# Decoder layer: attention plus state-space mixer, then top-4 mixture of experts

A Trainium2 kernel in raw Bass, and a series of changes to it. Each change is traced through the code, then its result is given.

The layer runs as five hand-synchronized engine programs, ordered only by semaphores. Weights arrive in slabs in `raw`; ACT writes the high part to `w_hi`, DVE the rest to `w_lo`, and PE multiplies both from a ring of three. In the expert loop each tile handles up to 64 tokens of one expert as six units of two slabs: four gate-up units and two down units, alternating between the two banks of `pt`. Units 0 to 3 are read by `clamp` and turned through `pa` into `actT`; units 4 and 5 are copied into `d_parts`, which the next `combine` adds into `pu`. `unit_read` rises six times per tile, `at_lo` four times and `d_hi` twice; in the passing kernel they start at 6, 4 and 2, and the waits carry those offsets.

## The inputs

The reference program's inputs, by name, type and shape:

~~~text
x: float32 [1, 256, 1024]
ln1_w: float32 [1, 1024]
w_in: float32 [1, 1024, 10272]
gate_b: float32 [1, 2, 1024]
q_norm_w: float32 [1, 64]
k_norm_w: float32 [1, 64]
conv_w: float32 [1, 4, 3072]
conv_b: float32 [1, 3072]
dt_bias: float32 [1, 32]
a_log: float32 [1, 32]
d_skip: float32 [1, 32]
ssd_norm_w: float32 [1, 2048]
w_o_attn: float32 [1, 1024, 1024]
w_o_ssd: float32 [1, 2048, 1024]
w_out: float32 [1, 1024, 1024]
ln2_w: float32 [1, 1024]
w_router: float32 [1, 1024, 32]
b_router: float32 [1, 32]
w_gate_up: float32 [1, 32, 1024, 2048]
b_gate_up: float32 [1, 32, 2048]
w_down: float32 [1, 32, 1024, 1024]
b_down: float32 [1, 32, 1024]
~~~

## The kernel

This version passes the check below. Parts that the changes do not touch are left out, as marked.

~~~python
from contextlib import ExitStack
import concourse.bass as bass
from concourse import mybir
F32 = mybir.dt.float32
F32R = mybir.dt.float32r
I32 = mybir.dt.int32
U32 = mybir.dt.uint32
ALU = mybir.AluOpType
ACT = mybir.ActivationFunctionType
AX = mybir.AxisListType
P = 128
T = 256
NT = T // P
D = 1024
KD = D // P
HEADS, HD = 16, 64
INNER = 2048
SH, SP_ = 32, 64
G, HG = 4, 8
NC_ = 2
EXPERTS, TOPK = 32, 4
FF = 1024
EPS = 1e-6
COL_V, COL_Z, COL_XBC, COL_DT, COL_G = 2048, 3072, 5120, 8192, 8224
ROWS = 64
OVER = T * TOPK // ROWS
TABLE = EXPERTS + OVER + 1
N = 512
RAW, RING = 4, 3
SLABS = 12
SCALE = HD ** -0.5
MASKED = -1e30
LIMIT, ALPHA = 7.0, 1.702
PRODUCTS = (
# ... lines 35 to 41 left out
INDEX = {pr: n for n, pr in enumerate(PRODUCTS)}
SLABS_OF = [4 if kind == "wos" else 2 for kind, _ in PRODUCTS]
FIRST_SLAB = [sum(SLABS_OF[:n]) for n in range(len(PRODUCTS))]
MIXER_SLABS = sum(SLABS_OF)
READ_BY_ACT = [kind in ("v", "z") for kind, _ in PRODUCTS]
TURNS = {}
TURN_SPLIT = []
def _turns(name, count, split):
    TURNS[name] = len(TURN_SPLIT)
    TURN_SPLIT.extend([split] * count)
# ... lines 52 to 64 left out
CROWS, IOTA, WSMALL = 10496, 10624, 10752
XS, BT, CT, BTOK, CBM, EE, XDT, XDEC, XSD = 0, 4096, 5120, 6144, 6656, 7680, 9728, 10240, 10752
SILU, CONV = EE, EE + 512
SZ, ZSQ, GN = 4096, 5120, 6144
H2, LN2, N2SQ = 0, 2048, 3072
HALF, SUM, GM, UC, SIG, T1, ACTV = 3072, 3584, 4096, 4352, 4608, 4864, 5120
ROUTE, BRAW, BDOWN = 5376, 7168, 9216
OVT = 5376
WORK = 11264
def decoder_layer(nc, x, ln1_w, w_in, gate_b, q_norm_w, k_norm_w, conv_w, conv_b, dt_bias, a_log,
# ... lines 75 to 78 left out
    def slab_source(n, s):
        kind, j = PRODUCTS[n]
        w, col = {
            "q": (w_in, N * j), "k": (w_in, 1024 + N * j), "v": (w_in, COL_V + N * j),
            "ga": (w_in, COL_G + N * j), "gs": (w_in, COL_G + D + N * j),
            "xbc": (w_in, COL_XBC + N * j), "z": (w_in, COL_Z + N * j),
            "woa": (w_o_attn, N * j), "wos": (w_o_ssd, N * j), "wout": (w_out, N * j),
        }[kind]
        return w[0, 4 * P * s:4 * P * (s + 1), col:col + N].rearrange("(k p) n -> p k n", p=P)
    def expert_slab_source(e, s):
        w, u = (w_gate_up, s // 2) if s < 8 else (w_down, s // 2 - 4)
        rows = w[0, bass.ds(e, 1), 4 * P * (s % 2):4 * P * (s % 2 + 1), N * u:N * (u + 1)]
        return rows.rearrange("a (k p) n -> p (a k) n", p=P)
    with ExitStack() as ctx:
        def sb(name, shape, dt=F32):
            return ctx.enter_context(nc.sbuf_tensor(name, shape, dt))
        def sem(name):
            return ctx.enter_context(nc.semaphore(name))
# ... lines 97 to 120 left out
        pu = ctx.enter_context(nc.psum_tensor("pu", [P, 4, N], F32))
        pt = ctx.enter_context(nc.psum_tensor("pt", [P, 2, N], F32))
        pa = ctx.enter_context(nc.psum_tensor("pa", [P, N], F32))
        pb = ctx.enter_context(nc.psum_tensor("pb", [P, N], F32))
# ... lines 125 to 212 left out
        gather_out = sem("gather_out")
        gather_read = sem("gather_read")
        ptab_out = sem("ptab_out")
        ptab_ready = sem("ptab_ready")
        grow_ready = sem("grow_ready")
        unit_out = sem("unit_out")
        unit_read = sem("unit_read")
        half_ready = sem("half_ready")
        gm_ready = sem("gm_ready")
        sig_ready = sem("sig_ready")
        act_ready = sem("act_ready")
        at_out = sem("at_out")
        turn_start = sem("turn_start")
        at_hi = sem("at_hi")
        at_lo = sem("at_lo")
        d_hi = sem("d_hi")
        combined = sem("combined")
        final = sem("final")
        over_tables = sem("over_tables")
        over_step = sem("over_step")
        block = ctx.enter_context(nc.Block())
        def w(at, n, *shape):
            v = work[:, at:at + n]
            return v.rearrange("p (a b) -> p a b", a=shape[0]) if shape else v
        hT = [part_a[:, i, :].rearrange("p (k t) -> p k t", k=KD) for i in range(2)]
        h2s = [part_a[:, i, :].rearrange("p (t d) -> p t d", t=NT) for i in range(2)]
        oT = [part_b[:, 2048 * i:2048 * (i + 1)].rearrange("p (k t) -> p k t", k=KD) for i in range(2)]
        yT = [part_b[:, 4096 * i:4096 * (i + 1)].rearrange("p (k t) -> p k t", k=2 * KD) for i in range(2)]
        conv_rows = w(CROWS, P)
        w_small = w(WSMALL, KD * SH, KD)
        qT = w(QT, 2048, KD)
# ... lines 244 to 269 left out
        HORNER = [1.0 / (2 * k + 1) for k in range(8, -1, -1)]
# ... lines 271 to 280 left out
            def expert(i, e):
                for s in range(SLABS):
                    sp.wait_ge(lo_ready, i * SLABS + (MIXER_SLABS + s - RAW + 1))
                    sp.dma_start(raw[:, s % RAW, :, :], expert_slab_source(e, s)).then_inc(raw_in[s % RAW], 16)
# ... lines 285 to 297 left out
        def _(pool):
            pool.dma_start(w(LN1, D), ln1_w.partition_broadcast(P).rearrange("p a d -> p (a d)")).then_inc(ln_in, 16)
            pool.dma_start(conv_rows[0:96, :], conv_w[0].rearrange("j (c q) -> (j c) q", q=P)).then_inc(params_in, 16)
            pool.dma_start(conv_rows[96:120, :], conv_b[0].rearrange("(c q) -> c q", q=P)).then_inc(params_in, 16)
            for j, src in enumerate((dt_bias, a_log, d_skip)):
                pool.dma_start(head_row[:, j, :], src.partition_broadcast(P).rearrange("p a d -> p (a d)")).then_inc(params_in, 16)
# ... lines 304 to 307 left out
            def link(ins):
                step[0] += 1
                ins.then_inc(pool_step, 1)
                pool.wait_ge(pool_step, step[0])
            pool.memset(ones[:, :], 1.0).then_inc(consts, 1)
            pool.memset(eps[:, :], EPS).then_inc(consts, 1)
            pool.memset(zero[:, :], 0.0).then_inc(consts, 1)
            link(pool.memset(mask[:, :], 0.0))
            link(pool.memset(esel[:, :], 0.0))
            link(pool.memset(ident[:, :], 1.0))
            pool.wait_ge(consts, 3)
            pool.affine_select(out=upper[:, :], in_=ones[:, :], compare_op=ALU.is_ge, fill=0.0, base=0,
                               pattern=[[1, P]], channel_multiplier=-1).then_inc(consts, 1)
            pool.affine_select(out=ident[:, :], in_=ones[:, :], compare_op=ALU.is_equal, fill=0.0, base=0,
                               pattern=[[1, P]], channel_multiplier=-1).then_inc(consts, 1)
            for at in (0, 2 * P):
                pool.affine_select(out=mask[:, at:at + P], in_=mask[:, at:at + P], compare_op=ALU.is_ge,
                                   fill=MASKED, base=0, pattern=[[-1, P]], channel_multiplier=1).then_inc(consts, 1)
            link(pool.iota(iota_i[:, :], pattern=[[0, 2], [1, ROWS]], base=0, channel_multiplier=0))
            link(pool.tensor_copy(iota_r[:, :], iota_i[:, :]))
# ... lines 328 to 331 left out
            link(pool.tensor_tensor(pmod[:, 0:1], pmod[:, 0:1], pmod[:, 1:2], ALU.add))
            pool.tensor_scalar(esel[:, 0:EXPERTS], iota_e[0:64, :], pmod[0:64, 0:1], None, ALU.is_equal).then_inc(consts, 1)
            def load_row(n):
                if n >= 2:
                    pool.wait_ge(row_used, n - 1)
                if n < 4:
                    src = gate_b[0, n // 2:n // 2 + 1, N * (n % 2):N * (n % 2 + 1)]
                else:
                    src = ssd_norm_w[0:1, N * (n - 4):N * (n - 3)]
                pool.dma_start(row[:, n % 2, :], src.partition_broadcast(P).rearrange("p a n -> p (a n)")).then_inc(row_in[n % 2], 16)
# ... lines 342 to 344 left out
            for n in range(NC_ * G):
                c, g = divmod(n, G)
                src = xs[:, c, N * g:N * (g + 1)].rearrange("p (h q) -> p h q", h=HG)
                def heads(a):
                    return a.rearrange("p (h a) -> p h a", a=1).broadcast_to([P, HG, SP_])
# ... lines 350 to 357 left out
                else:
                    pool.nop().then_inc(xdt_ready, 1)
                pool.tensor_tensor(w(XSD, N, HG), src, heads(head_row[:, 2, HG * g:HG * (g + 1)]), ALU.mult).then_inc(xdt_ready, 1)
            pool.wait_ge(y_ready, NC_ * G)
# ... lines 362 to 374 left out
        def _(pe):
            def split_products(dst, stat_parts, move_parts, first, last):
                passes = [(0, 0), (0, 1), (1, 0)]
                for q, (a, b) in enumerate(passes):
                    last_mm = pe.matmul(dst, stat_parts[a], move_parts[b], start=first and q == 0, stop=last and q == 2)
                return last_mm
            def product(n):
# ... lines 382 to 390 left out
                for s in range(SLABS_OF[n]):
                    g = FIRST_SLAB[n] + s
                    pe.wait_ge(lo_ready, g + 1)
                    for t in range(4 if kind == "xbc" else NT):
                        for kk in range(4):
                            k = 4 * s + kk
                            if kind == "xbc":
                                dst = pu[:, base + t // 2, T * (t % 2):T * (t % 2 + 1)]
                                cols = slice(P * t, P * (t + 1))
                                for q, (a, b) in enumerate([(0, 0), (0, 1), (1, 0)]):
                                    mm = pe.matmul(dst, (w_hi, w_lo)[a][:, g % RING, kk, cols], hT[b][:, k, :],
                                                   start=k == 0 and q == 0 and t % 2 == 0, stop=k == k_tiles - 1 and q == 2,
                                                   skip_group_check=t % 2 == 1)
                            else:
                                mm = split_products(pu[:, base + t, :], [m[:, k, P * t:P * (t + 1)] for m in moving],
                                                    [w_hi[:, g % RING, kk, :], w_lo[:, g % RING, kk, :]],
                                                    k == 0, k == k_tiles - 1)
                    mm.then_inc(slab_used, 1)
                pe.wait_ge(slab_used, FIRST_SLAB[n] + SLABS_OF[n])
                pe.nop().then_inc(prod_out, 1)
            def turn(n, blocks):
                if n >= 2:
                    pe.wait_ge(turn_hi, n - 1)
                    if TURN_SPLIT[n - 2]:
                        pe.wait_ge(turn_lo, sum(TURN_SPLIT[:n - 1]))
                for q, b in enumerate(blocks):
                    mm = pe.transpose(pt[:, n % 2, P * q:P * (q + 1)], b, ident[:, :])
                mm.then_inc(turn_out, 1)
            def turns_of_tokens(first, src, count):
                for r in range(count):
                    turn(first + r, [src(t, 2 * r + m) for m in range(2) for t in range(NT)])
            pe.wait_ge(consts, 8)
            pe.wait_ge(h_ready, 2)
            h = w(QN, 2048, NT)
            turns_of_tokens(TURNS["h"], lambda t, k: h[:, t, P * k:P * (k + 1)], 4)
            pe.wait_ge(params_in, 16 * 7)
            pe.transpose(pa[:, 0:120], conv_rows[0:120, :], ident[0:120, 0:120]).then_inc(conv_out, 1)
            pe.wait_ge(turn_lo, 4)
            pe.wait_ge(small_split, 1)
            for t in range(NT):
                for k in range(KD):
                    for q in range(4):
                        mm = pe.matmul(pb[:, SH * t:SH * (t + 1)], hT[q // 2][:, k, P * t:P * (t + 1)],
                                       (small_hi, small_lo)[q % 2][:, k, :], start=k == 0 and q == 0, stop=k == KD - 1 and q == 3)
            mm.then_inc(dt_out, 1)
            def qk_turns(n):
                kind, j = PRODUCTS[n]
                pe.wait_ge(qk_ready, n + 1)
                qn = w(QN, 1024, NT)
                turns_of_tokens(TURNS[(kind, j)], lambda t, m: qn[:, t, P * m:P * (m + 1)], 2)
# ... lines 441 to 443 left out
            pe.wait_ge(adt_ready, 1)
            pe.matmul(pb[:, 256:320], upper[:, :], dtb[:, 8, :], start=True, stop=True)
            pe.matmul(pb[:, 320:352], ones[:, :], dtb[:, 8, 0:SH], start=True, stop=True).then_inc(cs_out, 1)
            product(2)
            qk_turns(1)
# ... lines 449 to 453 left out
            def scores(hd):
                m, r = divmod(hd, 2)
                if hd == 0:
                    pe.wait_ge(turn_hi, TURNS[("k", 1)] + 2)
                    pe.wait_ge(decay_ready, 1)
                if hd >= 2:
                    pe.wait_ge(scores_read, hd - 1)
                rows = slice(HD * r, HD * (r + 1))
                pe.matmul(pt[:, hd % 2, 0:P], qT[rows, m, 0:P], kT[rows, m, 0:P], start=True, stop=True)
                pe.matmul(pt[:, hd % 2, P:3 * P], qT[rows, m, P:T], kT[rows, m, :], start=True, stop=True).then_inc(scores_out, 1)
            def turn_probs(hd):
                pe.wait_ge(probs_ready, hd + 1)
                if hd >= 1:
                    pe.wait_ge(pt_ready, hd)
                pr = w(PROBS + 3 * P * (hd % 4), 3 * P)
                for q in range(3):
                    mm = pe.transpose(pa[:, P * q:P * (q + 1)], pr[:, P * (0, 1, 2)[q]:P * (q + 1)], ident[:, :])
                mm.then_inc(probs_turned, 1)
            def values(hd):
# ... lines 473 to 482 left out
                pe.matmul(pb[rows, P:T], v_sb[:, 0, cols], p_t[:, P:2 * P], start=True, stop=False)
                pe.matmul(pb[rows, P:T], v_sb[:, 1, cols], p_t[:, 2 * P:3 * P], start=False, stop=True).then_inc(pv_out, 1)
            for hd in range(HEADS + 3):
                if hd < HEADS:
# ... lines 487 to 532 left out
            for n in range(NC_ * G):
# ... lines 534 to 544 left out
                if c == 0:
                    mm.then_inc(y_out, 1)
                    if g >= 1:
                        pe.wait_ge(state_ready, g)
                    pe.matmul(pb[:, :], b_tok[:, g, :], w(XDEC, N), start=True, stop=True).then_inc(state_out, 1)
                else:
                    pe.wait_ge(state_ready, G)
                    pe.matmul(pb[:, :], cT[:, g, P:T], state[:, g, :], start=True, stop=True).then_inc(y_out, 1)
                if n == 1 or n == 4:
                    if n == 1:
                        pe.wait_ge(o_lo, HEADS // 2)
                    product(INDEX[("woa", n // 4)])
            def z_turns(g):
                pe.wait_ge(yn_ready, 2 * g + 2)
                gn = w(GN, 1024, NT)
                turns_of_tokens(TURNS[("z", g)], lambda t, m: gn[:, t, P * m:P * (m + 1)], 2)
# ... lines 561 to 578 left out
            for t in range(NT):
                for k in range(KD):
                    for q in range(4):
                        mm = pe.matmul(pb[:, EXPERTS * t:EXPERTS * (t + 1)], oT[q // 2][:, k, P * t:P * (t + 1)],
                                       (small_hi, small_lo)[q % 2][:, k, :], start=k == 0 and q == 0, stop=k == KD - 1 and q == 3)
            mm.then_inc(logits_out, 1)
            pe.wait_ge(chosen, 1)
            m_sel = w(ROUTE, 64, NT)
            strict = w(ROUTE + 512, P)
            pe.matmul(pb[:, 64:96], strict, m_sel[:, 0, :], start=True, stop=True)
            pe.matmul(pb[:, 96:128], strict, m_sel[:, 1, :], start=True, stop=False)
            pe.matmul(pb[:, 96:128], ones[:, :], m_sel[:, 0, :], start=False, stop=True)
            for t in range(NT):
                pe.matmul(pb[:, 128:160], ones[:, :], m_sel[:, t, :], start=t == 0, stop=t == NT - 1)
            for t in range(NT):
                mm = pe.transpose(pa[0:EXPERTS, P * t:P * (t + 1)], gate[:, t, 0:EXPERTS], ident[:, :])
            mm.then_inc(rank_out, 1)
            pe.wait_ge(weights_tc, 1)
# ... lines 597 to 601 left out
            mm.then_inc(acc_open, 1)
            def gather(half, before):
                before()
                for kk in range(4):
                    k = 4 * half + kk
                    for part in range(2):
                        for t in range(NT):
                            mm = pe.matmul(pb[:, P * kk + ROWS * part:P * kk + ROWS * (part + 1)],
                                           h2s[part][:, t, P * k:P * (k + 1)], p_tr[:, t, 0:ROWS],
                                           start=t == 0, stop=t == NT - 1)
                mm.then_inc(gather_out, 1)
            def combine(i):
                pe.wait_ge(unit_read, i * 6 + 6)
                pe.wait_ge(d_hi, i * 2 + 2)
                for t in range(NT):
                    for hf in range(2):
                        for part in range(2):
                            mm = pe.matmul(pu[:, 2 * t + hf, :], p_rt[:, P * t:P * (t + 1)],
                                           d_parts[part][:, N * hf:N * (hf + 1)], start=False, stop=True,
                                           skip_group_check=True)
                mm.then_inc(combined, 1)
            def tile(i, shift):
                def unit_slab(v, s, operand, first, last):
                    g = 2 * v + s
                    slot_ = (MIXER_SLABS + g) % RING
                    pe.wait_ge(lo_ready, i * SLABS + (MIXER_SLABS + g + 1))
                    for kk in range(4):
                        for part, ring in enumerate((w_hi, w_lo)):
                            mm = pe.matmul(pt[:, v % 2, :], operand[:, 4 * s + kk, :], ring[:, slot_, kk, :],
                                           start=first and s == 0 and kk == 0 and part == 0,
                                           stop=last and s == 1 and kk == 3 and part == 1)
                    mm.then_inc(slab_used, 1)
                def done(v):
                    pe.wait_ge(slab_used, i * SLABS + (MIXER_SLABS + 2 * v + 2))
                    pe.nop().then_inc(unit_out, 1)
                def gate_up(v):
                    if v < 2:
                        pe.wait_ge(unit_read, i * 6 + 6)
                    else:
                        pe.wait_ge(unit_read, i * 6 + (v + 5))
                    if v == 0:
                        pe.wait_ge(bsel_ready, i + (1 + shift))
                        pe.wait_ge(gather_read, i * 2 + (2 + 2 * shift))
                    pe.matmul(pt[:, v % 2, :], b_sel, b_gu[:, N * v:N * (v + 1)], start=True, stop=False)
                    for s in range(2):
                        unit_slab(v, s, xeT, False, True)
                    done(v)
                def turn_act(j):
                    pe.wait_ge(act_ready, i * 4 + (j + 1))
                    pe.wait_ge(at_lo, i * 4 + (j + 4))
                    pe.nop().then_inc(turn_start, 1)
                    act = work[0:ROWS, ACTV:ACTV + 256]
                    for m in range(2):
                        mm = pe.transpose(pa[:, ROWS * (2 * j + m):ROWS * (2 * j + m + 1)], act[:, P * m:P * (m + 1)],
                                          ident[0:ROWS, 0:ROWS])
                    mm.then_inc(at_out, 1)
                gate_up(0)
                combine(i)
                for t in range(NT):
                    pe.transpose(pb[:, P * t:P * (t + 1)], p_tr[:, t, :].bitcast(F32), ident[:, :])
                for t in range(NT):
                    mm = pe.matmul(pb[0:ROWS, T:T + 1], p_tr[:, t, 0:ROWS].bitcast(F32), gate[:, t, bass.ds(i, 1)],
                                   start=t == 0, stop=t == NT - 1)
                mm.then_inc(ptab_out, 1)
                for v in range(1, 4):
                    gate_up(v)
                    turn_act(v - 1)
                def before_a():
                    pe.wait_ge(p_ready, i + (2 + shift))
                    pe.wait_ge(ptab_ready, i + 1)
                    pe.wait_ge(grow_ready, i + 1)
                gather(0, before_a)
                pe.wait_ge(unit_read, i * 6 + 9)
                pe.wait_ge(at_lo, i * 4 + 6)
                unit_slab(4, 0, actT, True, True)
                gather(1, lambda: pe.wait_ge(gather_read, i * 2 + (3 + 2 * shift)))
                turn_act(3)
                pe.wait_ge(at_lo, i * 4 + 8)
                unit_slab(4, 1, actT, True, True)
                done(4)
                pe.wait_ge(unit_read, i * 6 + 10)
                for s in range(2):
                    unit_slab(5, s, actT, True, True)
                done(5)
            pe.wait_ge(bias_split, 1)
            pe.wait_ge(tables, 3)
            gather(0, lambda: pe.wait_ge(p_ready, 1))
            gather(1, lambda: pe.wait_ge(gather_read, 1))
            with pe.Fori(0, EXPERTS) as i:
                tile(i, 0)
            n_over = pe.value_load(over_i[0:1, 0:1], min_val=0, max_val=OVER)
            with pe.If(n_over > 0):
                gather(0, lambda: (pe.wait_ge(p_ready, EXPERTS + 2), pe.wait_ge(gather_read, 2 * EXPERTS + 2)))
# ... lines 695 to 699 left out
        def _(act):
            step = [0]
            def link(ins):
                step[0] += 1
                ins.then_inc(act_step, 1)
                act.wait_ge(act_step, step[0])
            def hi(g):
                act.wait_ge(raw_in[g % RAW], 16 * (g // RAW + 1))
                if g >= RING:
                    act.wait_ge(slab_used, g - RING + 1)
                act.activation(w_hi[:, g % RING, :, :], raw[:, g % RAW, :, :], ACT.Copy).then_inc(hi_ready, 1)
            def split(n, slabs=None):
                for s in slabs or range(SLABS_OF[n]):
                    hi(FIRST_SLAB[n] + s)
            def turned(n, dst, shape=None):
                act.wait_ge(turn_out, n + 1)
                src = pt[:, n % 2, :]
                act.activation(dst, src.rearrange("p (a b) -> p a b", a=shape) if shape else src, ACT.Copy).then_inc(turn_hi, 1)
            def norm(at, src, out_stat, done_before):
                junk = w(at, 2048, NT)
                for t in range(NT):
                    act.activation(junk[:, t, :], src[:, t, :], ACT.Square, accum_out=stat[:, out_stat + t:out_stat + t + 1]).then_inc(squares, 1)
                act.wait_ge(squares, done_before + 2)
                act.activation(stat[:, out_stat + 2:out_stat + 4], stat[:, out_stat:out_stat + 2], ACT.Sqrt,
                               bias=eps[:, 0:1], scale=1.0 / D).then_inc(root, 1)
            act.wait_ge(consts, 3)
            act.wait_ge(x_in, 16)
            norm(QN, resid, 0, 0)
# ... lines 728 to 742 left out
            def qk_turned(n):
                kind, j = PRODUCTS[n]
                dst = qT if kind == "q" else kT
                for r in range(2):
                    turned(TURNS[(kind, j)] + r, dst[:, 4 * j + 2 * r:4 * j + 2 * r + 2, :], 2)
# ... lines 748 to 752 left out
            qk_turned(0)
            act.wait_ge(conv_out, 1)
            act.activation(conv_col[:, :], pa[:, 0:120], ACT.Copy).then_inc(conv_cols, 1)
            act.wait_ge(decay_ready, 1)
            act.activation(dtb[:, 10, 0:SH], dtb[:, 5, SH:2 * SH], ACT.Exp).then_inc(dt_exp, 1)
# ... lines 758 to 762 left out
            for j in range(2):
# ... lines 764 to 768 left out
                act.wait_ge(read_act, j + 1)
                act.nop().then_inc(v_ready, 1)
                if j == 0:
                    qk_turned(3)
            def exps(hd):
                act.wait_ge(max_ready, hd + 1)
                pr = w(PROBS + 3 * P * (hd % 4), 3 * P)
                st = 4 * (hd % 4)
                act.activation(pr[:, 0:P], pr[:, 0:P], ACT.Exp, bias=stat[:, st:st + 1], scale=SCALE,
                               accum_out=stat[:, st + 2:st + 3]).then_inc(exp_done, 1)
                act.activation(pr[:, P:3 * P], pr[:, P:3 * P], ACT.Exp, bias=stat[:, st + 1:st + 2], scale=SCALE,
                               accum_out=stat[:, st + 3:st + 4]).then_inc(exp_done, 1)
            def probs_back(hd):
                act.wait_ge(probs_turned, hd + 1)
                if hd >= 2:
                    act.wait_ge(pv_out, hd - 1)
                act.activation(w(PT + 3 * P * (hd % 2), 3 * P), pa[:, 0:3 * P], ACT.Copy).then_inc(pt_ready, 1)
            def o_part(hd):
                if hd % 2 == 1:
                    m = hd // 2
                    act.wait_ge(pv_out, hd + 1)
                    act.activation(oT[0][:, m, :], pb[:, 0:T], ACT.Copy).then_inc(o_hi, 1)
            def gates(n):
                kind, j = PRODUCTS[n]
                dst = mixed if kind == "ga" else gate_s
                act.wait_ge(gate_sum, 4 + n - INDEX[("ga", 0)] + 1)
                v = dst[:, :, N * j:N * (j + 1)]
                act.activation(v, v, ACT.Sigmoid).then_inc(gate_ready, 1)
# ... lines 797 to 830 left out
            def decay(n):
                act.wait_ge(decay_arg, n + 1)
                e = w(EE + 1024 * (n % 2), 1024)
                act.activation(e, e, ACT.Exp).then_inc(decay_exp, 1)
            for n in range(NC_ * G):
                decay(n)
                if 1 <= n <= G:
                    act.wait_ge(state_out, n)
                    act.activation(state[:, n - 1, :], pb[:, :], ACT.Copy).then_inc(state_ready, 1)
                if n == 1 or n == 4:
                    split(INDEX[("woa", n // 4)] + 1)
            for g in range(G):
# ... lines 843 to 847 left out
                act.wait_ge(read_act, 2 + g + 1)
                act.nop().then_inc(silu_z, 1)
                act.wait_ge(gated, g + 1)
                for t in range(NT):
# ... lines 852 to 880 left out
            act.wait_ge(rank_out, 1)
            act.activation(w(ROUTE + 640, T)[0:EXPERTS, :], pa[0:EXPERTS, 0:T], ACT.Copy).then_inc(weights_tc, 1)
            def gathered(half, count):
                act.wait_ge(gather_out, count)
                act.activation(xeT[:, 4 * half:4 * half + 4, :], pb[:, :].rearrange("p (k r) -> p k r", k=4),
                               ACT.Copy).then_inc(gather_read, 1)
            def tile(i, shift):
                def hi_part(s):
                    g = MIXER_SLABS + s
                    act.wait_ge(raw_in[g % RAW], i * (16 * SLABS // RAW) + 16 * (g // RAW + 1))
                    act.wait_ge(slab_used, i * SLABS + (g - RING + 1))
                    act.activation(w_hi[:, g % RING, :, :], raw[:, g % RAW, :, :], ACT.Copy).then_inc(hi_ready, 1)
                def at_hi_part(j):
                    act.wait_ge(at_out, i * 4 + (j + 1))
                    act.activation(actT[:, 2 * j:2 * j + 2, 0:ROWS],
                                   pa[:, P * j:P * (j + 1)].rearrange("p (k r) -> p k r", k=2), ACT.Copy).then_inc(at_hi, 1)
                for v in range(6):
                    hi_part(2 * v)
# ... lines 899 to 901 left out
                    if v < 4:
# ... lines 903 to 907 left out
                        if v == 0:
                            act.wait_ge(ptab_out, i + 1)
                            act.activation(p_rt, pb[:, 0:T], ACT.Copy).then_inc(ptab_ready, 1)
                        if v >= 1:
                            at_hi_part(v - 1)
                    if v == 3:
                        gathered(0, i * 2 + (3 + 2 * shift))
                    if v == 4:
                        gathered(1, i * 2 + (4 + 2 * shift))
                        at_hi_part(3)
                    if v >= 4:
                        act.wait_ge(unit_out, i * 6 + (v + 1))
                        act.activation(d_parts[0][:, N * (v - 4):N * (v - 3)], pt[:, v % 2, :], ACT.Copy).then_inc(d_hi, 1)
            act.nop().then_inc(d_hi, 2)
            gathered(0, 1)
            gathered(1, 2)
            with act.Fori(0, EXPERTS) as i:
                tile(i, 0)
            n_over = act.value_load(over_i[0:1, 0:1], min_val=0, max_val=OVER)
            with act.If(n_over > 0):
                gathered(0, 2 * EXPERTS + 3)
                gathered(1, 2 * EXPERTS + 4)
                with act.Fori(EXPERTS, n_over + EXPERTS) as i:
                    tile(i, 1)
                act.nop()
        @block.vector
        def _(dve):
            step = [0]
            def link(ins):
                step[0] += 1
                ins.then_inc(dve_step, 1)
                dve.wait_ge(dve_step, step[0])
            def lo(g):
                dve.wait_ge(hi_ready, g + 1)
                dve.tensor_tensor(w_lo[:, g % RING, :, :], raw[:, g % RAW, :, :], w_hi[:, g % RING, :, :],
                                  ALU.subtract).then_inc(lo_ready, 1)
            def split(n, slabs=None):
                for s in slabs or range(SLABS_OF[n]):
                    lo(FIRST_SLAB[n] + s)
            def turned_lo(n, dst, hi_part):
                dve.wait_ge(turn_hi, n + 1)
                dve.tensor_tensor(dst, pt[:, n % 2, :].rearrange("p (a b) -> p a b", a=2), hi_part, ALU.subtract).then_inc(turn_lo, 1)
            def norm(src, st, weight, dst, ready, roots):
                dve.wait_ge(root, roots)
                link(dve.reciprocal(stat[:, st + 4:st + 6], stat[:, st + 2:st + 4]))
                for t in range(NT):
                    dve.scalar_tensor_tensor(dst[:, t, :], src[:, t, :], stat[:, st + 4 + t:st + 5 + t], weight,
                                             ALU.mult, ALU.mult).then_inc(ready, 1)
# ... lines 956 to 964 left out
            def qk(n):
# ... lines 966 to 977 left out
                if kind == "q":
                    dve.tensor_tensor(qn, src, r, ALU.mult).then_inc(read_dve, 1)
                    dve.wait_ge(read_dve, n + 1)
                    dve.nop().then_inc(qk_ready, 1)
                else:
                    dve.tensor_tensor(qn, src, r, ALU.mult).then_inc(read_dve, 1)
# ... lines 984 to 1008 left out
            link(dve.tensor_copy(dtb[:, 5, :], pb[:, 256:320]))
            dve.tensor_tensor(dtb[:, 6, 0:SH], pb[:, 320:352], dtb[:, 5, 0:SH], ALU.subtract).then_inc(decay_ready, 1)
            dve.wait_ge(dt_exp, 4)
            dve.tensor_tensor(dtb[:, 11, 0:SH], dtb[:, 7, 0:SH], dtb[:, 10, SH:2 * SH], ALU.mult).then_inc(decay_ready, 1)
# ... lines 1013 to 1027 left out
            def normed(hd):
                dve.wait_ge(exp_done, 2 * hd + 2)
                pr = w(PROBS + 3 * P * (hd % 4), 3 * P)
                st = 4 * (hd % 4)
                link(dve.reciprocal(stat[:, 48 + st:50 + st], stat[:, st + 2:st + 4]))
                dve.tensor_scalar(pr[:, 0:P], pr[:, 0:P], stat[:, 48 + st:49 + st], None, ALU.mult)
                dve.tensor_scalar(pr[:, P:3 * P], pr[:, P:3 * P], stat[:, 49 + st:50 + st], None, ALU.mult).then_inc(probs_ready, 1)
            def o_part(hd):
                if hd % 2 == 1:
                    m = hd // 2
                    dve.wait_ge(o_hi, m + 1)
                    dve.tensor_tensor(oT[1][:, m, :], pb[:, 0:T], oT[0][:, m, :], ALU.subtract).then_inc(o_lo, 1)
            def gates(n):
                kind, j = PRODUCTS[n]
# ... lines 1042 to 1048 left out
                dve.wait_ge(read_dve, 4 + r + 1)
                dve.nop().then_inc(row_used, 1)
                dve.nop().then_inc(gate_sum, 1)
            for hd in range(HEADS + 4):
                if hd < HEADS:
# ... lines 1054 to 1063 left out
            def convolve(j):
# ... lines 1065 to 1084 left out
                dve.wait_ge(conv_done, 4 * j + 4)
                dve.nop().then_inc(read_dve, 1)
            for j in range(6):
                split(INDEX[("xbc", j)] + 1)
# ... lines 1089 to 1103 left out
            def y_sum(n):
# ... lines 1105 to 1108 left out
                if c == 1:
# ... lines 1110 to 1112 left out
                    link(dve.tensor_tensor(w(XDEC, N), w(XDEC, N), w(XSD, N), ALU.add))
                    dve.tensor_tensor(dst, pa[:, :], w(XDEC, N), ALU.add).then_inc(y_ready, 1)
                else:
                    dve.tensor_tensor(dst, pa[:, :], w(XSD, N), ALU.add).then_inc(y_ready, 1)
            def attention_part(n):
                j = n - INDEX[("woa", 0)]
                dve.wait_ge(prod_out, n + 1)
                dve.wait_ge(gate_ready, 2)
                base = 2 * (n % 2)
                v = mixed[:, :, N * j:N * (j + 1)]
                dve.tensor_tensor(v, pu[:, base:base + 2, :], v, ALU.mult).then_inc(read_dve, 1)
# ... lines 1124 to 1136 left out
            for g in range(G):
# ... lines 1138 to 1151 left out
                dve.wait_ge(yn_ready, 2 * g + 2)
                dve.nop().then_inc(row_used, 1)
                for q in range(2):
                    kk = slice(4 * g + 2 * q, 4 * g + 2 * q + 2)
                    turned_lo(TURNS[("z", g)] + q, yT[1][:, kk, :], yT[0][:, kk, :])
            def sum_part(n):
                j = n - INDEX[("wos", 0)]
                dve.wait_ge(prod_out, n + 1)
                dve.wait_ge(gate_ready, 4)
                base = 2 * (n % 2)
                v, gs = mixed[:, :, N * j:N * (j + 1)], gate_s[:, :, N * j:N * (j + 1)]
                dve.tensor_tensor(gs, pu[:, base:base + 2, :], gs, ALU.mult).then_inc(read_dve, 1)
                dve.wait_ge(read_dve, n + 1 - sum(READ_BY_ACT[:n]))
                dve.tensor_tensor(v, v, gs, ALU.add).then_inc(mixed_ready, 1)
# ... lines 1166 to 1214 left out
            def column(a):
                return a.rearrange("p t j -> p (t j)").rearrange("p (j a) -> p j a", a=1).broadcast_to([P, NT * TOPK, EXPERTS])
# ... lines 1217 to 1223 left out
            for t in range(NT):
                link(dve.tensor_reduce(gate[:, t, 0:EXPERTS], by_e[:, t], AX.X, ALU.add))
            dve.tensor_tensor(w(ROUTE + 512, P), upper[:, :], ident[:, :], ALU.subtract).then_inc(chosen, 1)
            dve.wait_ge(rank_out, 1)
            rk = w(ROUTE + 64, 64, NT)
            link(dve.tensor_scalar(rk, pb[:, 64:128].rearrange("p (t e) -> p t e", t=NT), 1.0, None, ALU.add))
            link(dve.tensor_tensor(rk, rk, m_sel, ALU.mult))
            link(dve.tensor_scalar(slot[:, :, 0:EXPERTS], rk, -1.0, None, ALU.add))
            link(dve.tensor_copy(count[:, :], pb[:, 128:160]))
            dve.nop().then_inc(tables, 1)
            link(dve.tensor_scalar(rk[:, 0, :], count[:, :], ROWS + 0.5, None, ALU.is_gt))
            for q in (2, 3):
                link(dve.scalar_tensor_tensor(rk[:, 0, :], count[:, :], ROWS * q + 0.5, rk[:, 0, :], ALU.is_gt, ALU.add))
            link(dve.tensor_reduce(over[:, 0:1], rk[:, 0, :], AX.X, ALU.add))
            link(dve.tensor_copy(over_i[0:1, 0:1], over[0:1, 0:1]))
            dve.nop().then_inc(tables, 1)
            for q in range(2):
                link(dve.memset(d_parts[q].bitcast(F32), 0.0))
            link(dve.memset(p_rt.bitcast(F32), 0.0))
            link(dve.memset(b_sel.bitcast(F32), 0.0))
            dve.nop().then_inc(unit_read, 6)
            dve.nop().then_inc(at_lo, 4)
            dve.nop().then_inc(tables, 1)
            def one_hot(i):
                for t in range(NT):
                    ins = dve.tensor_scalar(p_tr[:, t, :], iota_r[:, :], slot[:, t, bass.ds(i, 1)], None, ALU.is_equal)
                ins.then_inc(p_ready, 1)
            def bias_select(i):
                dve.tensor_scalar(b_sel[:, 0:ROWS], ones[0:64, 0:ROWS], esel[:, bass.ds(i, 1)], None, ALU.mult).then_inc(bsel_ready, 1)
            def tile(i, shift):
                def lo_part(s):
                    g = MIXER_SLABS + s
                    dve.wait_ge(hi_ready, i * SLABS + (g + 1))
                    dve.tensor_tensor(w_lo[:, g % RING, :, :], raw[:, g % RAW, :, :], w_hi[:, g % RING, :, :],
                                      ALU.subtract).then_inc(lo_ready, 1)
                def clamp(v):
                    dve.wait_ge(half_ready, i * 4 + (v + 1))
                    s_ = work[0:ROWS, SUM:SUM + N]
                    dve.tensor_tensor(s_, pt[0:ROWS, v % 2, :], work[0:ROWS, HALF:HALF + N], ALU.add).then_inc(unit_read, 1)
                    dve.wait_ge(unit_read, i * 6 + (v + 7))
                    gu = s_.rearrange("p (f two) -> p f two", two=2)
                    dve.tensor_scalar(work[0:ROWS, GM:GM + 256], gu[:, :, 0], LIMIT, None, ALU.min).then_inc(gm_ready, 1)
                    dve.tensor_scalar(work[0:ROWS, UC:UC + 256], gu[:, :, 1], LIMIT, -LIMIT, ALU.min, ALU.max)
                def swiglu(v):
                    dve.wait_ge(sig_ready, i * 4 + (v + 1))
                    if v == 0:
                        dve.wait_ge(ptab_ready, i + 1)
                        dve.tensor_copy(g_row[:, :], pb[0:ROWS, T:T + 1]).then_inc(grow_ready, 1)
                        dve.wait_ge(grow_ready, i + 1)
                    if v >= 1:
                        dve.wait_ge(at_out, i * 4 + v)
                    dve.scalar_tensor_tensor(work[0:ROWS, T1:T1 + 256], work[0:ROWS, GM:GM + 256], g_row[:, 0:1],
# ... lines 1276 to 1279 left out
                def at_lo_part(j):
                    dve.wait_ge(at_hi, i * 4 + (j + 1))
                    dve.tensor_tensor(actT[:, 2 * j:2 * j + 2, ROWS:P], pa[:, P * j:P * (j + 1)].rearrange("p (k r) -> p k r", k=2),
                                      actT[:, 2 * j:2 * j + 2, 0:ROWS], ALU.subtract).then_inc(at_lo, 1)
                for v in range(6):
                    lo_part(2 * v)
# ... lines 1286 to 1288 left out
                        swiglu(v)
                        if v >= 1:
                            at_lo_part(v - 1)
                    if v == 1:
                        dve.wait_ge(ptab_out, i + 1)
                        one_hot(i + 1)
                    if v == 3:
                        dve.wait_ge(unit_out, i * 6 + 4)
                        bias_select(i + 1)
                    if v == 4:
                        at_lo_part(3)
                    if v >= 4:
                        dve.wait_ge(d_hi, i * 2 + (v - 1))
                        dve.tensor_tensor(d_parts[1][:, N * (v - 4):N * (v - 3)], pt[:, v % 2, :],
                                          d_parts[0][:, N * (v - 4):N * (v - 3)], ALU.subtract).then_inc(unit_read, 1)
            one_hot(0)
            bias_select(0)
            with dve.Fori(0, EXPERTS) as i:
                tile(i, 0)
            n_over = dve.value_load(over_i[0:1, 0:1], min_val=0, max_val=OVER)
            with dve.If(n_over > 0):
                flags = w(OVT, 96)
                number = w(OVT + 96, 96)
                passes = w(OVT + 192, 96)
                which = w(OVT + 288, 96)
# ... lines 1314 to 1317 left out
                def along(a):
                    return a.rearrange("p (b m) -> p b m", b=1).broadcast_to([P, OVER, 96])
# ... lines 1320 to 1332 left out
                for t in range(NT):
# ... lines 1334 to 1340 left out
                    link(dve.tensor_reduce(gate[:, t, EXPERTS:EXPERTS + OVER], prod, AX.X, ALU.add))
                dve.nop().then_inc(over_tables, 1)
                dve.wait_ge(gather_out, 2 * EXPERTS + 2)
                one_hot(EXPERTS)
# ... lines 1345 to 1352 left out
_INS = ["x", "ln1_w", "w_in", "gate_b", "q_norm_w", "k_norm_w", "conv_w", "conv_b", "dt_bias", "a_log",
        "d_skip", "ssd_norm_w", "w_o_attn", "w_o_ssd", "w_out", "ln2_w", "w_router", "b_router",
        "w_gate_up", "b_gate_up", "w_down", "b_down"]
def kernel(**inputs):
# ... lines 1357 to 1361 left out
    for name in _INS:
        a = _np.ascontiguousarray(inputs[name])
        arrays[f"in_{name}"] = a
        args.append(nc.dram_tensor(f"in_{name}", a.shape, mybir.dt.from_np(a.dtype), kind="ExternalInput").ap())
    args.append(nc.dram_tensor("out_0", (1, T, D), F32, kind="ExternalOutput").ap())
# ... lines 1367 to 1370 left out
~~~

## The check

Each version is built for the chip and then run in the instruction-level simulator with its race detector on. The run must end, and the outputs must be finite and agree with the reference within bounds. A version can fail by a data race (a PSUM bank conflict among them), a semaphore race, a deadlock, NaN or inf, wrong values, a read of memory that it has not written, or a refusal by the build. The simulator fills memory that was never written with NaN and refuses most reads of bytes that still belong to an earlier tile.

## Change 1, to the kernel above

~~~diff
--- before.py
+++ after.py
@@ -1260,7 +1260,7 @@
                     dve.wait_ge(half_ready, i * 4 + (v + 1))
                     s_ = work[0:ROWS, SUM:SUM + N]
                     dve.tensor_tensor(s_, pt[0:ROWS, v % 2, :], work[0:ROWS, HALF:HALF + N], ALU.add).then_inc(unit_read, 1)
-                    dve.wait_ge(unit_read, i * 6 + (v + 7))
+                    dve.wait_ge(unit_read, i * 6 + (v + 1))
                     gu = s_.rearrange("p (f two) -> p f two", two=2)
                     dve.tensor_scalar(work[0:ROWS, GM:GM + 256], gu[:, :, 0], LIMIT, None, ALU.min).then_inc(gm_ready, 1)
                     dve.tensor_scalar(work[0:ROWS, UC:UC + 256], gu[:, :, 1], LIMIT, -LIMIT, ALU.min, ALU.max)
@@ -1298,7 +1298,7 @@
                     if v == 4:
                         at_lo_part(3)
                     if v >= 4:
-                        dve.wait_ge(d_hi, i * 2 + (v - 1))
+                        dve.wait_ge(d_hi, i * 2 + (v - 3))
                         dve.tensor_tensor(d_parts[1][:, N * (v - 4):N * (v - 3)], pt[:, v % 2, :],
                                           d_parts[0][:, N * (v - 4):N * (v - 3)], ALU.subtract).then_inc(unit_read, 1)
             one_hot(0)
~~~

The change lowers two DVE waits in `tile`, the `unit_read` wait in `clamp` by 6 and the `d_hi` wait before the `d_parts[1]` subtraction by 2. Two things are to be checked: whether `clamp` reads `SUM` only after its own `tensor_tensor` has written it, and whether the subtraction reads `d_parts[0]` only after ACT's copy of the same tile has written it.

`clamp` writes `SUM` with a `tensor_tensor` that ends in `.then_inc(unit_read, 1)`, and its first `tensor_scalar` reads every second one of those 512 columns through `gu`. Ahead of the loop `dve.nop().then_inc(unit_read, 6)` has put 6 on the semaphore, and each tile adds 6. When `clamp(v)` of tile `i` starts its add, the count is `6i + 6 + v`; the new wait asks `6i + v + 1`. In tile 0 with `v` = 0 that is 6 against 1, so the wait is met before the add has finished. The Trainium skill's VectorE page says that a same-engine read after write needs a semaphore, because the drain is no fence. The read of `SUM` is unordered with its write.

`act.nop().then_inc(d_hi, 2)` puts 2 on `d_hi`, and ACT's copy for `v` raises it to `2i + v - 1`. The new wait asks `2i + v - 3`, already met, so the subtraction can read `d_parts[0]` before the copy. This second race begins at `v` = 4; `swiglu(0)` already needs `clamp(0)`, so the race on `SUM` is met first.

Verdict: it fails with a data race.

Result: the version failed with a data race.

~~~text
RaceCondition: Single-core race (core 0)
READ(work) without proper synchronization with prior op WRITE(work) which is DVE instruction #446, but this READ is only synchronized with DVE instructions through #445.
Prior Instruction I-5545 : DVE TensorTensor wait:S[half_ready]>=R[DVE_tmp_5542] out=[dt.float32@work_set+3584:[[11264, 64], [1, 512]]] in=[dt.float32@pt_set:[[1024, 64], [1, 512]], dt.float32@work_set+3072:[[11264, 64], [1, 512]]] op=AluOpType.add  update:S[unit_read]++1
[cut]
~~~

## Change 2, to the kernel above

~~~diff
--- before.py
+++ after.py
@@ -676,10 +676,10 @@
                 unit_slab(4, 0, actT, True, True)
                 gather(1, lambda: pe.wait_ge(gather_read, i * 2 + (3 + 2 * shift)))
                 turn_act(3)
-                pe.wait_ge(at_lo, i * 4 + 8)
+                pe.wait_ge(at_lo, i * 4 + 4)
                 unit_slab(4, 1, actT, True, True)
                 done(4)
-                pe.wait_ge(unit_read, i * 6 + 10)
+                pe.wait_ge(unit_read, i * 6 + 4)
                 for s in range(2):
                     unit_slab(5, s, actT, True, True)
                 done(5)
~~~

The change lowers PE's `at_lo` wait before `unit_slab(4, 1, ...)` by 4 and its `unit_read` wait before the `unit_slab(5, ...)` loop by 6. Two things are to be checked: whether `unit_slab(4, 1, ...)` reads `actT` only after `at_lo_part(3)` of the same tile has written it, and whether `unit_slab(5, ...)` writes `pt[:, 1, :]` only after `clamp(3)` has read it.

`unit_slab(4, 1, actT, True, True)` reads `operand[:, 4 * s + kk, :]`, blocks 4 to 7 of `actT`. Blocks 6 and 7 are filled after `turn_act(3)`: ACT's `at_hi_part(3)` copies columns 384 to 511 of `pa` into them, then `at_lo_part(3)` writes the other half. With the initial 4, that last write brings `at_lo` to `4i + 8`. The new wait asks `4i + 4`, and `turn_act(3)` has just waited for `4i + 7`, so it is met on arrival. The remaining wait, on `lo_ready`, counts weight slabs. `at_hi_part(3)` waits only for the `at_out` of `turn_act(3)`, so PE's read of block 6 and ACT's write of it are unordered.

`unit_slab(5, ...)` starts `pt[:, 1, :]`, which `clamp(3)` reads. `gate_up(3)` already waited for `6i + 8`, so `6i + 4` holds nothing. The bank is still kept: the `4i + 7` includes `at_lo_part(2)`, which DVE reaches behind `swiglu(3)`, user of the `GM` of `clamp(3)`, and `clamp(3)` holds DVE until its add is counted. The failure is the race on `actT`.

Verdict: it fails with a data race.

Result: the version failed with a data race.

~~~text
RaceCondition: Single-core race (core 0)
WRITE(part_b) without proper synchronization with prior op READ(part_b) which is PE instruction #2360, but this WRITE is only synchronized with PE instructions through #2354.
Prior Instruction I-3334 :  PE Matmult out=[dt.float32@pt_set:[[1024, 128], [1, 512]]] in=[dt.float32r@w_lo_set+5120:[[6144, 128], [1, 512]], dt.float32r@part_b_set+1792:[[8192, 128], [1, 128]]] start_tensor_calc=False stop_tensor_calc=False tile_size=(128, 128) tile_position=(0, 0) 
Current Instruction I-4395 : ACT Activation wait:S[at_out]>=R[Activation_tmp_4366] out=[dt.float32r@part_b_set+1792:[[8192, 128], [128, 2], [1, 64]]] in=[dt.float32@pa_set+384:[[512, 128], [1, 128]], 0, 1, 0] func=ActivationFunctionType.Copy  update:S[at_hi]++1
~~~

## Change 3, to the kernel above

~~~diff
--- before.py
+++ after.py
@@ -611,8 +611,8 @@
                                            start=t == 0, stop=t == NT - 1)
                 mm.then_inc(gather_out, 1)
             def combine(i):
-                pe.wait_ge(unit_read, i * 6 + 6)
-                pe.wait_ge(d_hi, i * 2 + 2)
+                pe.wait_ge(unit_read, i * 6)
+                pe.wait_ge(d_hi, i * 2)
                 for t in range(NT):
                     for hf in range(2):
                         for part in range(2):
~~~

The change lowers the two waits at the head of `combine`, on `unit_read` by 6 and on `d_hi` by 2. Two things are to be checked: whether the `unit_read` wait in `gate_up(0)` orders `combine(i)` in `tile` after both `d_parts` are written, and whether every call of `combine` outside `tile` is likewise ordered after the last `d_parts` writes.

In `tile`, `gate_up(0)` stands before `combine(i)` and waits for `unit_read` at `6i + 6`: the initial 6 and six per earlier tile. The sixth of tile `i - 1` comes from the subtraction at `v` = 5, which writes `d_parts[1]` and has waited for `d_hi` at `2(i - 1) + 4`, ACT's second copy into `d_parts[0]`. Inside `tile` both parts are written before `combine(i)` reads them.

A tile fills `d_parts` at `v` = 4 and 5, after its own `combine(i)`, so each call adds what the tile before it left, and the last tile's product falls to a call behind the loop. `gate_up` is local to `tile`, so no `gate_up(0)` stands between that tile and the call. After `n` tiles the waits ask `6n` and `2n`; with the initial 6 and 2, both counts were reached by the tiles before the last one. PE ends the last tile with `done(5)`, whose `unit_out` is what ACT's copy of `pt[:, 1, :]` waits for. That copy follows PE's last instruction in the tile, and neither wait holds the matmul with `hf` = 1 until it has written the second half of `d_parts[0]`.

Verdict: it fails with a data race.

Result: the version failed with a data race.

~~~text
RaceCondition: Single-core race (core 0)
READ(part_b) without proper synchronization with prior op WRITE(part_b) which is Activation instruction #1163, but this READ is only synchronized with Activation instructions through #1162.
Prior Instruction I-4411 : ACT Activation wait:S[unit_out]>=R[Activation_tmp_4408] out=[dt.float32r@part_b_set+2560:[[8192, 128], [1, 512]]] in=[dt.float32@pt_set+512:[[1024, 128], [1, 512]], 0, 1, 0] func=ActivationFunctionType.Copy  update:S[d_hi]++1
Current Instruction I-3717 :  PE Matmult out=[dt.float32@pu_set+512:[[2048, 128], [1, 512]]] in=[dt.float32r@part_b_set+2560:[[8192, 128], [1, 512]], dt.float32r@part_b_set+6144:[[8192, 128], [1, 128]]] start_tensor_calc=False stop_tensor_calc=True tile_size=(128, 128) tile_position=(0, 0) 
~~~

## Change 4, to the kernel above

~~~diff
--- before.py
+++ after.py
@@ -611,8 +611,8 @@
                                            start=t == 0, stop=t == NT - 1)
                 mm.then_inc(gather_out, 1)
             def combine(i):
-                pe.wait_ge(unit_read, i * 6 + 6)
-                pe.wait_ge(d_hi, i * 2 + 2)
+                pe.wait_ge(unit_read, i * 6)
+                pe.wait_ge(d_hi, i * 2)
                 for t in range(NT):
                     for hf in range(2):
                         for part in range(2):
@@ -636,9 +636,9 @@
                     pe.nop().then_inc(unit_out, 1)
                 def gate_up(v):
                     if v < 2:
-                        pe.wait_ge(unit_read, i * 6 + 6)
+                        pe.wait_ge(unit_read, i * 6 + v - 1 if v == 1 else i * 6)
                     else:
-                        pe.wait_ge(unit_read, i * 6 + (v + 5))
+                        pe.wait_ge(unit_read, i * 6 + (v - 1))
                     if v == 0:
                         pe.wait_ge(bsel_ready, i + (1 + shift))
                         pe.wait_ge(gather_read, i * 2 + (2 + 2 * shift))
@@ -648,7 +648,7 @@
                     done(v)
                 def turn_act(j):
                     pe.wait_ge(act_ready, i * 4 + (j + 1))
-                    pe.wait_ge(at_lo, i * 4 + (j + 4))
+                    pe.wait_ge(at_lo, i * 4 + j)
                     pe.nop().then_inc(turn_start, 1)
                     act = work[0:ROWS, ACTV:ACTV + 256]
                     for m in range(2):
@@ -671,15 +671,15 @@
                     pe.wait_ge(ptab_ready, i + 1)
                     pe.wait_ge(grow_ready, i + 1)
                 gather(0, before_a)
-                pe.wait_ge(unit_read, i * 6 + 9)
-                pe.wait_ge(at_lo, i * 4 + 6)
+                pe.wait_ge(unit_read, i * 6 + 3)
+                pe.wait_ge(at_lo, i * 4 + 2)
                 unit_slab(4, 0, actT, True, True)
                 gather(1, lambda: pe.wait_ge(gather_read, i * 2 + (3 + 2 * shift)))
                 turn_act(3)
-                pe.wait_ge(at_lo, i * 4 + 8)
+                pe.wait_ge(at_lo, i * 4 + 4)
                 unit_slab(4, 1, actT, True, True)
                 done(4)
-                pe.wait_ge(unit_read, i * 6 + 10)
+                pe.wait_ge(unit_read, i * 6 + 4)
                 for s in range(2):
                     unit_slab(5, s, actT, True, True)
                 done(5)
@@ -918,7 +918,6 @@
                     if v >= 4:
                         act.wait_ge(unit_out, i * 6 + (v + 1))
                         act.activation(d_parts[0][:, N * (v - 4):N * (v - 3)], pt[:, v % 2, :], ACT.Copy).then_inc(d_hi, 1)
-            act.nop().then_inc(d_hi, 2)
             gathered(0, 1)
             gathered(1, 2)
             with act.Fori(0, EXPERTS) as i:
@@ -1241,8 +1240,6 @@
                 link(dve.memset(d_parts[q].bitcast(F32), 0.0))
             link(dve.memset(p_rt.bitcast(F32), 0.0))
             link(dve.memset(b_sel.bitcast(F32), 0.0))
-            dve.nop().then_inc(unit_read, 6)
-            dve.nop().then_inc(at_lo, 4)
             dve.nop().then_inc(tables, 1)
             def one_hot(i):
                 for t in range(NT):
@@ -1260,7 +1257,7 @@
                     dve.wait_ge(half_ready, i * 4 + (v + 1))
                     s_ = work[0:ROWS, SUM:SUM + N]
                     dve.tensor_tensor(s_, pt[0:ROWS, v % 2, :], work[0:ROWS, HALF:HALF + N], ALU.add).then_inc(unit_read, 1)
-                    dve.wait_ge(unit_read, i * 6 + (v + 7))
+                    dve.wait_ge(unit_read, i * 6 + (v + 1))
                     gu = s_.rearrange("p (f two) -> p f two", two=2)
                     dve.tensor_scalar(work[0:ROWS, GM:GM + 256], gu[:, :, 0], LIMIT, None, ALU.min).then_inc(gm_ready, 1)
                     dve.tensor_scalar(work[0:ROWS, UC:UC + 256], gu[:, :, 1], LIMIT, -LIMIT, ALU.min, ALU.max)
@@ -1298,7 +1295,7 @@
                     if v == 4:
                         at_lo_part(3)
                     if v >= 4:
-                        dve.wait_ge(d_hi, i * 2 + (v - 1))
+                        dve.wait_ge(d_hi, i * 2 + (v - 3))
                         dve.tensor_tensor(d_parts[1][:, N * (v - 4):N * (v - 3)], pt[:, v % 2, :],
                                           d_parts[0][:, N * (v - 4):N * (v - 3)], ALU.subtract).then_inc(unit_read, 1)
             one_hot(0)
~~~

The change removes the initial increments of `d_hi`, `unit_read` and `at_lo` and lowers the waits on them in PE and DVE code. Two things are to be checked: whether each wait on these semaphores still stands for the same producing instruction as before, and whether `combine(0)` is ordered after the memsets of `d_parts` and `p_rt` without those increments.

A tile raises `unit_read` six times: four `clamp` adds, then the subtractions at `v` = 4 and 5. Without the initial 6, `clamp(v)` brings the count to `6i + v + 1`, which is what its own wait asks. `gate_up(v)` asks `6i + v - 1` for `v >= 2`, the raise of `clamp(v - 2)`; its conditional gives `6i` for both `v` = 0 and 1, all of the tile before. The 3 and 4 before units 4 and 5 are `clamp(2)` and `clamp(3)`. `at_lo_part(j)` brings `at_lo` to `4i + j + 1`, so 2, 4 and `j` stand for parts 1, 3 and `j - 1`. ACT's copy brings `d_hi` to `2i + v - 3`, as DVE asks. Offset and waits fall together, by 6, 4 and 2.

`combine(0)` now asks 0 of both semaphores. The four memsets go through `link`, which waits for each one, and stand before the third `dve.nop().then_inc(tables, 1)`. PE passes `pe.wait_ge(tables, 3)` before its loop, so `combine(0)` reads written zeros in `d_parts` and `p_rt`.

Verdict: it passes the check.

Result: the version passed the check.

## Change 5, to the kernel above

~~~diff
--- before.py
+++ after.py
@@ -636,9 +636,9 @@
                     pe.nop().then_inc(unit_out, 1)
                 def gate_up(v):
                     if v < 2:
-                        pe.wait_ge(unit_read, i * 6 + 6)
+                        pe.wait_ge(unit_read, i * 6 + v - 1 if v == 1 else i * 6)
                     else:
-                        pe.wait_ge(unit_read, i * 6 + (v + 5))
+                        pe.wait_ge(unit_read, i * 6 + (v - 1))
                     if v == 0:
                         pe.wait_ge(bsel_ready, i + (1 + shift))
                         pe.wait_ge(gather_read, i * 2 + (2 + 2 * shift))
~~~

The change lowers the `unit_read` waits in `gate_up` by 6 and leaves the initial increment of 6 in place. Two things are to be checked: whether `gate_up(0)` writes `pt[:, 0, :]` only after the previous tile's `d_parts` reads of it, and whether `gate_up(v)` for `v >= 2` writes its `pt` half only after `clamp(v - 2)` has read it.

ACT's copy and DVE's subtraction at `v` = 4 read `pt[:, 0, :]`. `gate_up(0)` of the next tile asks only `6i`, which the initial 6 meets early. But in tile `i - 1` `unit_slab(5, 0, ...)` has waited on `lo_ready` for slab 10. `lo_part(10)` heads DVE's pass `v` = 5, behind that subtraction, which itself waited on `d_hi` for ACT's copy. The Trainium skill's PSUM page calls VectorE's queue a strict FIFO, so PE goes on only after both reads. For `pt[:, 1, :]`, `combine(i)` stands before `gate_up(1)` and still waits for `6i + 6`, the subtraction at `v` = 5 included.

For `v >= 2` the request `6i + v - 1` is also met early. PE has by then passed the `lo_ready` waits of `gate_up(v - 1)`, whose first slab is `2v - 2`: slab 2 for `v` = 2, slab 4 for `v` = 3. DVE's `lo_part(2v - 2)` heads pass `v - 1`, behind `swiglu(v - 2)`, which uses the `GM` that `clamp(v - 2)` makes. `clamp` holds DVE on `unit_read` until its add, the reader of `pt`, is counted. Both halves are free when written.

Verdict: it passes the check.

Result: the version passed the check.
